# A change to a kernel

A Trainium2 kernel in Tile. Each change is traced through the code before it is run; then its result is given, and at the end why.

## The inputs

From the reference program:

~~~python
D_MODEL = 1024
BATCH = 1
SEQ = 512
DEPTH = 1
FOX_HEADS = 8
FOX_HEAD_DIM = 64
FOX_WIDTH = FOX_HEADS * FOX_HEAD_DIM
DIFF_HEADS = 4
DIFF_QK_DIM = 64
DIFF_V_DIM = 2 * DIFF_QK_DIM
DIFF_WIDTH = DIFF_HEADS * DIFF_V_DIM
BRANCH_WIDTH = 512
N_BRANCHES = 2
BLOCK_Q = 128
ROPE_THETA = 10000.0
NORM_EPS = 1e-6
SUBLN_EPS = 1e-5
SPLIT_SIZES = [
    FOX_WIDTH,
    FOX_WIDTH,
    FOX_WIDTH,
    FOX_HEADS,
    FOX_WIDTH,
    DIFF_HEADS * 2 * DIFF_QK_DIM,
    DIFF_HEADS * 2 * DIFF_QK_DIM,
    DIFF_WIDTH,
    DIFF_WIDTH,
    N_BRANCHES * D_MODEL,
]
N_IN = sum(SPLIT_SIZES)
SPLIT_POINTS = [int(v) for v in np.cumsum(SPLIT_SIZES)[:-1]]
MEM_LEN = 256
A_HEADS = 8
A_HEAD_DIM = 64
A_WIDTH = A_HEADS * A_HEAD_DIM
MOBA_BLOCK = 256
MOBA_TOPK = 3
Q_BLOCK = 128
G_HEADS = 4
G_WIDTH = D_MODEL - A_WIDTH
G_HEAD_V = G_WIDTH // G_HEADS
G_KEY_WIDTH = G_WIDTH // 2
G_HEAD_K = G_KEY_WIDTH // G_HEADS
G_GATE_RANK = 16
G_GATE_NORM = 16.0
G_CHUNK = 64
X_HEADS = 4
def setup_inputs(seed=0):
    out = dict(first_inputs(seed))
    for name, value in second_inputs(seed + 1).items():
        if name != "x":
            out[name + "_2"] = value
    return out
def setup_inputs(seed=0):
    import zlib
    import numpy as np
    out = dict(_drawn_inputs(seed))
    spreads = {}
    factors = {'b_gate_2': 3.925,
     'g_norm_2': 4.151,
     'norm_xattn_2': 8.0,
     'norm_mem_2': 8.0,
     'norm_mlp_2': 6.568}
    for name, (base, spread) in spreads.items():
        noise = np.random.default_rng([zlib.crc32(name.encode()), seed]).standard_normal(out[name].shape)
        drawn = base * np.exp(spread * noise) if base else spread * noise
        out[name] = __import__('jax').numpy.asarray(drawn.astype(out[name].dtype))
    for name, factor in factors.items():
        out[name] = (out[name] * factor).astype(out[name].dtype)
    return out
~~~

## The kernel

This version passes the check below. Parts that the changes do not touch are left out, as marked.

~~~python
import math
from contextlib import ExitStack
import numpy as np
import concourse.bass as bass
import concourse.tile as tile
from concourse import mybir
from concourse._compat import with_exitstack
from concourse.masks import make_identity
F32 = mybir.dt.float32
F32R = mybir.dt.float32r
U8 = mybir.dt.uint8
AF = mybir.ActivationFunctionType
# ... lines 13 to 15 left out
P = 128
T = 512
D = 1024
NT = T // P
# ... lines 20 to 24 left out
class Event:
    def __init__(self):
        self.at = None
class Weave:
    def __init__(self, tc):
        self.tc, self.nc = tc, tc.nc
        self.now, self.last = 0.0, None
        self.streams = []
# ... lines 33 to 39 left out
    def mm(self, o, lhsT, rhs, start, stop):
        self.nc.tensor.matmul(o, lhsT, rhs, start=start, stop=stop)
        n, m = o.free_size(), o.partition_size()
        if rhs.dtype == F32R:
            self._chain(max(n * 0.4219, 107 if m > 64 else 53))
        else:
            self._chain(4 * max(n * 0.4219, 53))
    def mm3(self, o, lh, ll, rh, rl, start, stop):
        self.mm(o, lh, rh, start, False)
        self.mm(o, lh, rl, False, False)
        self.mm(o, ll, rh, False, stop)
    def transpose(self, o, i, ident):
        self.nc.tensor.transpose(o, i, ident)
        self._chain(109)
    def add(self, gen, first=False):
        item = [gen, 0.0, None]
        self.streams.insert(0, item) if first else self.streams.append(item)
    def run(self):
        while self.streams:
            soonest = None
            for item in list(self.streams):
                gen, at, ev = item
                if ev is not None:
                    if ev.at is None:
                        continue
                    at = ev.at
                if at <= self.now:
                    try:
                        y = next(gen)
                        item[1], item[2] = (0.0, y) if isinstance(y, Event) else (self.now + (y or 0.0), None)
                    except StopIteration:
                        self.streams.remove(item)
                    break
# ... lines 73 to 78 stand in the diff
def two_block_kernel(ctx: ExitStack, tc: tile.TileContext, a: dict, out: bass.AP):
    nc = tc.nc
    x_in = a["x"][0]
    w_in, w_branch, w_out = a["w_in"][0], a["w_branch"][0], a["w_out"][0]
# ... lines 83 to 90 stand in the diff
    ps_acc = ctx.enter_context(tc.tile_pool(name="ps_acc", bufs=4, space=PSUM))
    ps = ctx.enter_context(ExitStack())
    ps_att = ps.enter_context(tc.tile_pool(name="ps_att", bufs=1, space=PSUM))
    pe = Weave(tc)
    def acc_bank():
        return ps_acc.tile([P, 512], F32, tag="acc", name="acc")
    def sc_bank():
        return ps_att.tile([P, 512], F32, tag="sc", name="sc", bufs=2)
    def tp_bank():
        return ps_att.tile([P, 512], F32, tag="tp", name="tp")
    def av_bank():
        return ps_att.tile([P, 512], F32, tag="av", name="av")
    ident = const.tile([P, P], F32, name="ident")
# ... lines 104 to 113 left out
    def ev(name):
        return events.setdefault(name, Event())
    def done(name, after=0.0):
        ev(name).at = pe.now + after
    def split(h, l, src, scale=None):
        hf = h.bitcast(F32)
        if scale is None:
            nc.scalar.copy(h, src)
            nc.vector.tensor_tensor(l, src, hf, op=ALU.subtract)
        else:
            nc.scalar.activation(h, src, AF.Copy, scale=scale)
            nc.vector.scalar_tensor_tensor(l, src, scale, hf, op0=ALU.mult, op1=ALU.subtract)
    def pair(pool, shape, tag, bufs=1):
        h = pool.tile(shape, F32R, tag=tag + "_h", name=tag + "_h", bufs=bufs)
        l = pool.tile(shape, F32R, tag=tag + "_l", name=tag + "_l", bufs=bufs)
        return h, l
    queue, loaded = [], []
    AHEAD = 2
    LAT1, LATO, LATP = 4500.0, 4000.0, 4000.0
    def load_w(src):
        k, c = src.shape[0] // P, src.shape[1]
        raw = wts.tile([P, k * c], F32, tag="raw", name="raw", bufs=3)
        nc.sync.dma_start(raw.rearrange("p (k c) -> p k c", c=c), src.rearrange("(k p) c -> p k c", p=P))
        wh = wts.tile([P, k * c], F32R, tag="wh", name="wh")
        wl = wts.tile([P, k * c], F32R, tag="wl", name="wl")
        split(wh, wl, raw)
        loaded.append(tuple(z.rearrange("p (k c) -> p k c", c=c) for z in (wh, wl)))
    def ahead(n):
        while len(loaded) < n and queue:
# ... lines 143 to 146 left out
    class ProjT:
        def __init__(self, srcT, src, evac, need=(), name=None, lat=None, n=T, bank=None, parts=None):
            self.srcT, self.evac, self.need, self.name, self.lat, self.n = srcT, evac, need, name, lat or LATP, n
            self.kts = src.shape[0] // P
            cw = 1024 // self.kts
            self.blocks = [src[:, c:c + cw] for c in range(0, src.shape[1], cw)]
            self.cw, self.bank = cw, bank
            queue.extend(self.blocks)
        def part(self, acc, w, c, lo, hi):
            (xh, xl), (wh, wl) = self.srcT, w
            for k in range(self.kts):
                pe.mm3(acc[:, lo:hi], wh[:, k, c], wl[:, k, c], xh[:, k, lo:hi], xl[:, k, lo:hi],
                       k == 0, k == self.kts - 1)
                yield 0
        def run(self):
            for e in self.need:
                yield ev(e)
            m = 0
            for _ in self.blocks:
                w = next_w()
                for j in range(self.cw // P):
                    acc = (self.bank or acc_bank)()
                    yield from self.part(acc, w, slice(j * P, j * P + P), 0, self.n)
                    self.evac(m, acc[:, :self.n])
                    if self.name:
                        done(self.name if len(self.blocks) * self.cw == P else f"{self.name}{m}", self.lat)
                    m += 1
    class LateT:
        def __init__(self, jobs, first, last):
            self.jobs, self.first, self.last = jobs, first, last
# ... lines 177 to 191 left out
    class ProjN:
        def __init__(self, srcT, src, evac, need=(), tiles=None, name=None, nt=NT, depth=2, cut=0, knead=None,
                     kts=None, lat=2500.0):
            self.srcT, self.evac, self.need, self.tiles = srcT, evac, need, tiles
            self.name, self.nt, self.lat, self.cut, self.knead = name, nt, lat, cut, knead or {}
            self.n = src.shape[0] // (2 * P)
            self.flat = self.n - depth
            self.kts = kts or range(0, 2 * self.n, 2)
            queue.extend(src[k * P:(k + 2) * P, :] for k in self.kts)
# ... lines 201 to 242 left out
    class Do:
        def __init__(self, f):
            self.run = f
    def stream(jobs):
        for j in jobs:
            yield from j.run()
# ... lines 249 to 262 left out
    def gain(pool, ap, bufs=2):
# ... lines 264 to 266 left out
    def norm_t(pool, src, g, dst, t, name, lat, gap=1700.0, parts=None):
        xn = pool.tile([P, D], F32, tag="xn", name="xn", bufs=2)
        rs = rstd_of(parts or [sumsq(src, xn)])
        for c in (slice(0, 512), slice(512, D)):
            nc.vector.scalar_tensor_tensor(xn[:, c], src[:, c], rs, g[:, c], op0=ALU.mult, op1=ALU.mult)
        yield lat
        for k0 in range(0, 8, 4):
            tp = tp_bank()
            for k in range(4):
                pe.transpose(tp[:, k * P:k * P + P], xn[:, (k0 + k) * P:(k0 + k + 1) * P], ident)
            s = slice(t * P, t * P + P)
            split(dst[0][:, k0:k0 + 4, s], dst[1][:, k0:k0 + 4, s], tp.rearrange("p (k s) -> p k s", s=P))
            yield gap
        done(f"{name}{t}", 700.0)
# ... lines 281 to 292 stand in the diff
            return self.pool.tile([P, T], dtype, tag=tag, name=tag, bufs=2)
        def o(self, tag="o", bufs=2):
            return self.pool.tile([P, T], F32, tag=tag, name=tag, bufs=bufs)
        def gate(self, z):
            th = self.wk("th")
            nc.scalar.activation(th, z, AF.Tanh, scale=0.5)
            zg = self.pool.tile([P, T], F32, tag="zg", name="zg", bufs=self.zg_bufs)
            nc.vector.scalar_tensor_tensor(zg, th, 1.0, z, op0=ALU.add, op1=ALU.mult)
            return zg
        def probs(self, s, n, window):
            p = self.wk("p")
            m = small.tile([P, 1], F32, tag="m", name="m")
            nc.vector.tensor_tensor_reduce(out=p[:, :n], in0=s[:, :n], in1=window, scale=1.0, scalar=HUGE,
                                           op0=ALU.add, op1=ALU.min, accum_out=m)
            sm = small.tile([P, 1], F32, tag="sm", name="sm")
            nc.scalar.activation(p[:, :n], p[:, :n], AF.Exp, bias=m, scale=-1.0, accum_out=sm)
# ... lines 309 to 319 stand in the diff
            qs = slice(i * P, i * P + P)
            if extra is not None:
                pe.mm(s[:, :n], extra[0], extra[1][:, :n], True, False)
            pe.mm(s[:, :n], q[0][part, qs], k[0][part, :n], extra is None, False)
# ... lines 324 to 351 stand in the diff
        def log_sigmoid(self, zs, shape):
            nas = [self.wk("na")[:shape[0], :shape[1]] for _ in zs]
            for z, na in zip(zs, nas):
# ... lines 355 to 359 left out
                nc.vector.scalar_tensor_tensor(z, z, 0.0, na, op0=ALU.min, op1=ALU.subtract)
        def head_norms(self, os, gsc, zgs, dst, k0, eps, name):
            lns = []
            for o in os:
                sq = self.wk("sq")
                nc.scalar.activation(sq, o, AF.Square)
                sh, sl = pair(self.pool, [P, T], "sqs")
                split(sh, sl, sq)
                yield 6500.0
                ms = sc_bank()
                pe.mm(ms, ones, sh, True, False)
                pe.mm(ms, ones, sl, False, True)
                ln = self.wk("ln")
                nc.scalar.activation(ln, ms, AF.Ln, bias=eps)
                lns.append(ln)
            for h, (o, ln, zg) in enumerate(zip(os, lns, zgs)):
# ... lines 376 to 378 left out
                split(dst[0][:, k0 + h, :], dst[1][:, k0 + h, :], o)
            done(name, 7000.0)
        def qk_evac(self, store, tag, scale):
            def f(n, acc):
                t = (self.qk(tag + "_h"), self.qk(tag + "_l"))
# ... lines 384 to 392 stand in the diff
                if nxt > i and any(ev(e).at is None or ev(e).at > pe.now for e in w["need"]):
                    break
                for e in w["need"]:
                    yield ev(e)
                with tc.high_priority():
# ... lines 398 to 433 stand in the diff
    mixT = pair(big, [P, 8, T], "mixT")
    def cols(base, t, n=1):
        return w_in[:, base + P * t:base + P * (t + n)]
    def cols2(base, t, n=1):
        return w_in2[:, base + P * t:base + P * (t + n)]
# ... lines 439 to 450 stand in the diff
            xt = n1.tile([P, D], F32, tag="xt", name="xt", bufs=4)
            nc.sync.dma_start(xt, x_in[t * P:t * P + P, :])
            xts.append(xt)
            if t == 0:
                g = gain(n1, a["g_pre"])
# ... lines 456 to 464 stand in the diff
        att = Att(a1, 8, 4)
        wf = a1.tile([P, 8, 8], F32, name="wf")
        nc.scalar.dma_start(wf, w_in[:, 1536:1544].rearrange("(k p) c -> p k c", p=P))
        wfh, wfl = pair(a1, [P, 8, 8], "wfs")
        split(wfh, wfl, wf)
        bf = a1.tile([8, 1], F32, name="bf")
        nc.scalar.dma_start(bf, a["b_forget"].rearrange("o h -> h o"))
        selr = a1.tile([P, 8], F32, name="selr")
        nc.scalar.dma_start(selr, a["c_sel"])
        sel = a1.tile([P, 8], F32R, name="sel")
        nc.vector.tensor_copy(sel, selr)
        crow = a1.tile([P, T], F32R, name="crow")
        nc.vector.memset(crow.bitcast(F32), 0.0)
        def forget():
            fs = sc_bank()
            for k in range(8):
                pe.mm3(fs[:8, :], wfh[:, k, :], wfl[:, k, :], hT[0][:, k, :], hT[1][:, k, :], k == 0, k == 7)
# ... lines 482 to 516 left out
        def rope_evac(store, tag, scale):
            def f(n, acc):
                raw, sw = att.wk("raw"), att.wk("sw")
# ... lines 520 to 542 left out
        qs, ks, zgs, dq, dk, dz = [], [], [], [], [], []
        def fox_qk(t):
            need = [f"foxs{t - 2}"] if t > 1 else []
            return [ProjT(hT, cols(0, t), att.qk_evac(qs, "q", -0.125), need, f"q{t}"),
                    ProjT(hT, cols(512, t), att.qk_evac(ks, "k", None), need, f"k{t}")]
        def fox_z(t):
            return [ProjT(hT, cols(1544, t), lambda n, acc: zgs.append(att.gate(acc)), name=f"z{t}")]
        jobs = [Do(forget)] + fox_qk(0) + fox_z(0) + fox_qk(1) + [Do(bias_rows)] + fox_z(1) + fox_z(2) + fox_z(3)
        jobs += fox_qk(2) + fox_qk(3)
        def diff_qk(h):
            need = [f"foxs{h + 2}"] if h < 2 else [f"diffs{h - 2}"]
            return [ProjT(hT, cols(2056, h), rope_evac(dq, "q", -0.125), need, f"dq{h}", 12000.0),
                    ProjT(hT, cols(2568, h), rope_evac(dk, "k", None), need, f"dk{h}", 12000.0)]
# ... lines 556 to 565 stand in the diff
                t = tgp.tile([P, T], F32, tag="tg", name="tg", bufs=5)
                nc.scalar.activation(t, acc, AF.Tanh, scale=0.5)
# ... lines 568 to 570 left out
        def b_evac(b, m0):
            def f(n, acc):
                t = th[b, m0 + n]
                nc.vector.scalar_tensor_tensor(t, t, 1.0, acc, op0=ALU.add, op1=ALU.mult)
                if b == 1:
                    nc.gpsimd.tensor_tensor(t, t, th[0, m0 + n], op=ALU.add)
                    split(mT[0][:, m0 + n, :], mT[1][:, m0 + n, :], t, 0.5)
            return f
        def gates(c, b):
            return [ProjT(hT, cols(4104 + 1024 * b, 2 * c, 2), g_evac(b, 2 * c))]
        def branch(b, c, need=()):
# ... lines 582 to 588 stand in the diff
            u = {"need": [f"q{t}", f"k{t}", "crow"], "n": 128 * (i + 1)}
            part = slice(64 * (h % 2), 64 * (h % 2) + 64)
            def scores():
                s, n = att.scores(qs[t], ks[t], part, i, (sel[:, h:h + 1].to_broadcast([P, P]), crow))
                if h % 2 and i == NT - 1:
                    done(f"foxs{t}")
# ... lines 595 to 610 stand in the diff
        def diff_unit(h, i, os=[]):
            u = {"need": [f"dq{h}", f"dk{h}"] + ["fox3"] * (h + i == 0), "n": 128 * (i + 1) + 300}
            def scores():
                pr = []
                for b in range(2):
                    s, n = att.scores(dq[h], dk[h], slice(64 * b, 64 * b + 64), i)
                    pr.append(att.probs(s, n, win[:, T - n:]))
                if i == NT - 1:
                    done(f"diffs{h}")
                (p1, r1), (p2, r2) = pr
# ... lines 621 to 637 stand in the diff
        mT += pair(m1, [P, 8, T], "mT")
        gp = gain(m1, a["g_post"])
        gn = gain(m1, a["norm_mix_2"])
        ys = [m1.tile([P, D], F32, tag="y", name="y", bufs=4) for _ in range(NT)]
        xts, yss = {}, {}
        def y_norm(t, y):
            yn = m1.tile([P, D], F32, tag="xn", name="yn", bufs=2)
            rs = rstd_of(yss[t])
            for c, e in ((slice(0, 512), nc.gpsimd), (slice(512, D), nc.vector)):
                nc.vector.scalar_tensor_tensor(yn[:, c], y[:, c], rs, gp[:, c], op0=ALU.mult, op1=ALU.mult)
                e.tensor_tensor(y[:, c], yn[:, c], xts[t][:, c], op=ALU.add)
            nc.scalar.dma_start(x1[t * P:t * P + P, :], y)
            yield from norm_t(m1, y, gn, hT, t, "h2_", 11000.0, 1800.0)
        def y_evac(c):
            def f(t, acc):
                s = slice(512 * c, 512 * c + 512)
                yss.setdefault(t, []).append(sumsq(acc, ys[t][:, s]))
                nc.scalar.copy(ys[t][:, s], acc)
                if c == 1:
                    xts[t] = m1.tile([P, D], F32, tag="xt", name="xt", bufs=1)
                    nc.scalar.dma_start(xts[t], x_in[t * P:t * P + P, :])
                    pe.add(y_norm(t, ys[t]), True)
            return f
        jobs = branch(1, 0, ["dn1"])
        for c in range(1, 4):
# ... lines 663 to 670 stand in the diff
    tgs.close()
    with tc.tile_pool(name="a2", bufs=1) as a2:
        att = Att(a2, 8, 4)
        gn2 = a2.tile([P, 1], F32, name="gn2")
        nc.scalar.dma_start(gn2, a["g_norm_2"].rearrange("o e -> e o"))
        nc.vector.tensor_scalar(gn2, gn2, 0.5, None, op0=ALU.mult)
        eps6 = a2.tile([P, 1], F32, name="eps6")
        nc.vector.memset(eps6, 1e-6)
        msk = a2.tile([P, 8, P], U8, name="msk")
        for i in range(2):
            mraw = att.wk("mraw")
            nc.scalar.dma_start(mraw, a["c_lvl"][:, 512 * i:512 * i + 512])
            nc.vector.tensor_copy(msk[:, 4 * i:4 * i + 4, :], mraw.rearrange("p (l c) -> p l c", c=P))
        wg = att.wk("wg")[:, :P].rearrange("p (k c) -> p k c", c=16)
        nc.scalar.dma_start(wg, w_in2[:, 2560:2576].rearrange("(k p) c -> p k c", p=P))
        wgh, wgl = pair(a2, [P, 8, 16], "wgs")
        split(wgh, wgl, wg)
        wu = att.wk("wu")[:16, :256]
        nc.scalar.dma_start(wu, a["w_gate_up_2"][0])
        wuh, wul = pair(a2, [16, 256], "wus")
        split(wuh, wul, wu)
        bg = a2.tile([P, 2], F32, name="bg")
        nc.scalar.dma_start(bg, a["b_gate_2"][0].rearrange("(t p) -> p t", p=P))
        qg, kg, bc, tots, tot2s, zgs = [], [], [], [], [], []
        def decays():
            keep = att.wk("keep")
            nc.vector.memset(keep, 1.0)
            nc.vector.memset(keep.rearrange("p (a b) -> p a b", b=P)[:, :, 0:1], 0.0)
            yield ev("h2_3")
            gl = sc_bank()
            for k in range(8):
                pe.mm3(gl[:16, :], wgh[:, k, :], wgl[:, k, :], hT[0][:, k, :], hT[1][:, k, :], k == 0, k == 7)
                yield 0
            gls = pair(a2, [P, T], "sqs")
            glh, gll = gls[0][:16, :], gls[1][:16, :]
            split(glh, gll, gl[:16, :])
            yield 2500.0
            zs = []
            for t in range(2):
                s = sc_bank()
                c = slice(t * P, t * P + P)
                pe.mm3(s, wuh[:, c], wul[:, c], glh, gll, True, True)
                z = att.wk("za")
                nc.vector.tensor_scalar(z, s, bg[:, t:t + 1], None, op0=ALU.add)
                zs.append(z)
                yield 0
            att.log_sigmoid(zs, (P, T))
            for t in range(2):
                b = a2.tile([P, T], F32, name=f"bc{t}")
                nc.vector.tensor_tensor_scan(b, keep, zs[t], 0.0, op0=ALU.mult, op1=ALU.add)
# ... lines 721 to 754 left out
        def gla_scores():
            for t in range(2):
                for h in (2 * t, 2 * t + 1):
                    at = a2.tile([P, NT, P], F32, tag="at", name="at", bufs=4)
# ... lines 759 to 761 left out
            pend = []
            for i, (t, l, w) in enumerate(todo):
                for e in (f"qg{t}", f"kg{t}", f"b{t}"):
                    yield ev(e)
                while len(pend) < 2 and i + len(pend) < len(todo) and todo[i + len(pend)][0] == t:
                    _, l2, w2 = todo[i + len(pend)]
                    pend.append(level(t, w2) if w2 else (None, 0.0))
                dd, at = pend.pop(0)
# ... lines 770 to 774 left out
        def across(t):
            q, k, b = qg[t], kg[t], bc[t]
            e1, e2 = att.wk("e1"), att.wk("e2")
# ... lines 778 to 787 left out
            nc.scalar.activation(e2[:, P:2 * P], b[:, P:2 * P], AF.Exp, scale=-1.0 / 16, bias=tots[t][:, 1:2])
            nc.scalar.activation(e2[:, 2 * P:3 * P], b[:, 2 * P:3 * P], AF.Exp, scale=1.0 / 16)
            nc.scalar.activation(e2[:, 3 * P:], b[:, 3 * P:], AF.Exp, scale=1.0 / 16, bias=tots[t][:, 2:3])
            nc.gpsimd.tensor_tensor(e2[:, :2 * P], e2[:, :2 * P], k[:, :2 * P], op=ALU.mult)
            nc.vector.tensor_tensor(e2[:, 2 * P:], e2[:, 2 * P:], q[:, 2 * P:], op=ALU.mult)
            done(f"gla{t}", 6000.0)
            return e1, e2
        def gla_out():
            yield ev("levels")
            es = [across(t) for t in range(2)]
            os = []
            for h in range(4):
# ... lines 800 to 805 stand in the diff
                    pe.mm(s1[:, i * P:i * P + P], e1[part, i * P:i * P + P], e1[part, (i + 1) * P:(i + 2) * P], True, True)
                for i in range(2):
                    pe.mm(s2[:, i * 256:i * 256 + 256], e2[part, i * P:i * P + P], e2[part, 2 * P:], True, True)
                split(*att.pts(0, 0, NT, 1, 1), ats[h])
                split(*att.pts(0, 1, 2, 2, 2), s1.rearrange("p (b u c) -> p b u c", u=2, c=P)[:, :, 0, :])
# ... lines 811 to 827 stand in the diff
            part = slice(64 * (h % 2), 64 * (h % 2) + 64)
            def scores():
                if i == 0:
                    for g in ([0, 1] if h == 0 else [h + 1] if h < 7 else []):
                        wns[g] = att.wk("wn")
                        nc.scalar.dma_start(wns[g], bass.AP(rows.tensor, rows.offset + g * P * NWIN + 127,
                                                            [[NWIN - 1, P], [1, T]]))
                s, n = att.scores(qs[t], ks[t], part, i)
                if h % 2 and i == NT - 1:
                    done(f"mobas{t}")
# ... lines 838 to 856 stand in the diff
            return [ProjT(hT, cols2(0, t), att.qk_evac(qs, "q", -0.125), need, f"mq{t}"),
                    ProjT(hT, cols2(512, t), att.qk_evac(ks, "k", None), need, f"mk{t}")]
        def gqk(t):
            return [ProjT(hT, cols2(1536, t), gl_evac(qg, ["q_h", "k_h"][t], 0.125), name=f"qg{t}"),
                    ProjT(hT, cols2(1792, t), gl_evac(kg, ["q_l", "k_l"][t], 1.0), name=f"kg{t}")]
# ... lines 862 to 874 stand in the diff
        pe.run()
    vps.close()
    xres = ctx.enter_context(tc.tile_pool(name="xres", bufs=1)).tile([P, NT, D], F32, name="xres")
    nc.scalar.dma_start(xres, x1.rearrange("(t p) d -> p t d", p=P))
    def add_res(pool, g, name, lat, gap):
        parts = {}
        def evac(c):
            def f(t, acc):
                y = xres[:, t, 512 * c:512 * c + 512]
                nc.vector.tensor_tensor(y, acc, y, op=ALU.add)
                parts.setdefault(t, []).append(sumsq(y, acc))
# ... lines 886 to 889 left out
    with ExitStack() as xa:
# ... lines 891 to 893 left out
        with tc.tile_pool(name="x2n", bufs=1) as x2n:
# ... lines 895 to 902 left out
            def vx_evac(c):
                def f(t, acc):
                    s = slice(512 * c, 512 * c + 512)
                    split(vx[0][:, t, s], vx[1][:, t, s], acc)
# ... lines 907 to 910 left out
            jobs = [Do(out2[0].rest), out2[1]]
            jobs.append(ProjT(memT, w_xkv[:, :D], lambda n, acc: split(kx[0][:, n, :], kx[1][:, n, :], acc),
                              ["mem0", "mem1"], "kx", n=256))
            jobs += [ProjN(memT, w_xkv[:, D + 512 * c:D + 512 * c + 512], vx_evac(c), nt=2, name=f"vx{c}") for c in range(2)]
            pe.add(mem_norms())
            pe.add(stream(jobs))
# ... lines 917 to 922 stand in the diff
                    qx[h] = pair(x2, [P, 2, T], "qx", bufs=2)
                split(qx[h][0][:, n, :], qx[h][1][:, n, :], acc, 1.0 / 16)
            return f
        def cross_unit(h, i):
            u = {"need": [f"qx{h}_1"] + [f"h3_{t}" for t in range(4)], "n": 256}
            qi = slice(i * P, i * P + P)
            def scores():
                q = qx[h]
                s = sc_bank()
                for d in range(2):
                    pe.mm3(s[:, :256], q[0][:, d, qi], q[1][:, d, qi], kx[0][:, 2 * h + d, :], kx[1][:, 2 * h + d, :],
                           d == 0, d == 1)
                if i == NT - 1:
                    done(f"cxs{h}")
                m = small.tile([P, 1], F32, tag="m", name="m")
                nc.vector.tensor_reduce(m, s[:, :256], axis=mybir.AxisListType.X, op=ALU.max, negate=True)
                p = x2.tile([P, 256], F32, tag="px", name="px", bufs=3)
                sm = small.tile([P, 1], F32, tag="sm", name="sm")
                nc.scalar.activation(p, s[:, :256], AF.Exp, bias=m, accum_out=sm)
                r = small.tile([P, 1], F32, tag="r", name="r")
# ... lines 943 to 949 stand in the diff
                tp = tp_bank()
# ... lines 951 to 958 stand in the diff
                    for j in range(2):
                        pe.mm3(av, vx[0][:, j, c], vx[1][:, j, c], pt[0][:, j, :], pt[1][:, j, :], j == 0, j == 1)
                    split(mixT[0][:, 2 * h + d, :], mixT[1][:, 2 * h + d, :], av)
                    if d == 0:
                        yield 1800.0
                done(f"cx{h}")
                done(f"cxo{h}", 3000.0)
            u["scores"], u["turn"] = scores, turn
            if i == NT - 1:
                u["out"] = out
            return u
        jobs = [ProjT(hT, w_xq[:, 256 * h:256 * h + 256], q_evac(h),
                      [f"h3_{t}" for t in range(4)] + ([f"cxs{h - 2}"] if h > 1 else []), f"qx{h}_") for h in range(4)]
        gml = gain(x2, a["norm_mlp_2"], bufs=1)
# ... lines 973 to 979 stand in the diff
    ps_up = ctx.enter_context(tc.tile_pool(name="ps_up", bufs=4, space=PSUM))
    with tc.tile_pool(name="f2", bufs=1) as f2:
        gf = gain(f2, a["norm_final_2"].rearrange("(o d) -> o d", o=1), bufs=1)
        uT = pair(f2, [P, 16, T], "uT")
        def up_bank():
            return ps_up.tile([P, 512], F32, tag="up", name="up")
        def u_evac(m):
            def f(n, acc):
# ... lines 988 to 990 left out
                split(uT[0][:, m, :], uT[1][:, m, :], r)
# ... lines 992 to 1009 left out
        jobs = []
# ... lines 1011 to 1057 left out
~~~

## The check

Each version is built for the chip and then run in the instruction-level simulator with its race detector on. The run must end, and the outputs must be finite and agree with the reference within bounds. A version can fail by a data race, a semaphore race, a deadlock, NaN or inf, wrong values, a read of memory that it has not written, or a refusal by the build. The simulator fills memory that was never written with NaN and refuses most reads of bytes that still belong to an earlier tile. Tile gives a tile its slot at its first write; tiles of one tag take their slots in the order in which the code first writes them, while other ready work may be reordered; a deadlock over slots is found when the kernel is built.

## Change 1, to the kernel above

~~~diff
--- before.py
+++ after.py
@@ -73,6 +73,7 @@
                 soonest = at if soonest is None else min(soonest, at)
             else:
                 assert soonest is not None, "streams wait for each other"
+                assert self.now < 4e6
                 IDLE.append((self.now, soonest - self.now))
                 self.now = soonest
 @with_exitstack
@@ -83,8 +84,9 @@
     w_in2, w_out2 = a["w_in_2"][0], a["w_out_2"][0]
     w_xq, w_xkv, w_xo = a["w_xq_2"][0], a["w_xkv_2"][0], a["w_xo_2"][0]
     w_up, w_down = a["w_up_2"][0], a["w_down_2"][0]
+    WB = 3
     const = ctx.enter_context(tc.tile_pool(name="const", bufs=1))
-    wts = ctx.enter_context(tc.tile_pool(name="wts", bufs=4))
+    wts = ctx.enter_context(tc.tile_pool(name="wts", bufs=WB))
     big = ctx.enter_context(tc.tile_pool(name="big", bufs=1))
     small = ctx.enter_context(tc.tile_pool(name="small", bufs=8))
     dram = ctx.enter_context(tc.tile_pool(name="dram", bufs=1, space=DRAM))
@@ -281,12 +283,14 @@
     class Att:
         def __init__(self, pool, wk_bufs, zg_bufs):
             self.pool, self.wk_bufs, self.zg_bufs = pool, wk_bufs, zg_bufs
-            self.ptt = pair(pool, [P, 1664], "pt")
+            self.ptt = pair(pool, [P, 2560], "pt")
+            self.free = [0, 1]
         def pts(self, j, i, nj=1, step=1, istep=0, w=P):
             return [bass.AP(z.tensor, z.offset + 384 * j + P * i, [list(z.ap[0]), [384 * step + P * istep, nj], [1, w]])
                     for z in self.ptt]
-        def row(self, j):
-            return [z[:, 512 * j:512 * j + T - P * j] for z in self.ptt]
+        def row(self, j, b):
+            o = 2048 - 384 * j if b else 512 * j
+            return [z[:, o:o + T - P * j] for z in self.ptt]
         def wk(self, name="wk"):
             return self.pool.tile([P, T], F32, tag="wk", name=name, bufs=self.wk_bufs)
         def qk(self, tag, dtype=F32R):
@@ -309,11 +313,17 @@
             r = small.tile([P, 1], F32, tag="r", name="r")
             nc.vector.reciprocal(r, sm)
             return p, r
-        def transposed(self, p, i):
+        def transposed(self, p, i, b):
             tp = tp_bank()
             for j in range(i + 1):
-                pe.transpose(tp[:, j * P:j * P + P], p[:, j * P:j * P + P], ident)
-            split(*self.pts(0, i, i + 1), tp[:, :(i + 1) * P].rearrange("p (j s) -> p j s", s=P))
+                k = i - j if b else j
+                pe.transpose(tp[:, k * P:k * P + P], p[:, j * P:j * P + P], ident)
+            if b:
+                pts = [bass.AP(z.tensor, z.offset + 2048 - 384 * i, [list(z.ap[0]), [512, i + 1], [1, P]])
+                       for z in self.ptt]
+            else:
+                pts = self.pts(0, i, i + 1)
+            split(*pts, tp[:, :(i + 1) * P].rearrange("p (j s) -> p j s", s=P))
         def scores(self, q, k, part, i, extra=None):
             n = (i + 1) * P
             s = sc_bank()
@@ -324,28 +334,29 @@
             pe.mm(s[:, :n], q[0][part, qs], k[1][part, :n], False, False)
             pe.mm(s[:, :n], q[1][part, qs], k[0][part, :n], False, True)
             return s, n
-        def values64(self, v, h, u):
+        def values64(self, v, h, u, b):
             part = slice(64 * (h % 2), 64 * (h % 2) + 64)
             av = av_bank()
-            vv = v.rearrange("p t (h c) -> p t h c", c=P)
+            vv = [z.rearrange("p (h c) -> p h c", c=P)[:, h, :] for z in v]
             for j in range(NT):
                 c = slice(j * P, T)
-                ph, pl = self.row(j)
+                ph, pl = self.row(j, b)
                 if j == 0:
-                    pe.mm(av, vv[:, 0, h, :], ph, True, False)
-                pe.mm(av[:64, c], vv[:, j, h, :64], pl, False, False)
+                    pe.mm(av, vv[0], ph, True, False)
+                pe.mm(av[:64, c], vv[j][:, :64], pl, False, False)
                 if j > 0:
-                    pe.mm(av[:, c], vv[:, j, h, :], ph, False, j == NT - 1)
+                    pe.mm(av[:, c], vv[j], ph, False, j == NT - 1)
+            self.free.append(b)
             lo = self.wk("lo")
             nc.scalar.copy(lo[:64, :], av[64:, :])
             nc.vector.tensor_tensor(u[part, :], av[:64, :], lo[:64, :], op=ALU.add)
-        def values128(self, v, h):
+        def values128(self, v, h, b):
             av = av_bank()
             for j in range(NT):
                 c = slice(j * P, T)
                 e = slice(h * P, h * P + P)
-                e2 = slice(512 + h * P, 512 + h * P + P)
-                pe.mm3(av[:, c], v[:, j, e], v[:, j, e2], *self.row(j), j == 0, j == NT - 1)
+                pe.mm3(av[:, c], v[0][:, j, e], v[1][:, j, e], *self.row(j, b), j == 0, j == NT - 1)
+            self.free.append(b)
             o = self.o()
             nc.scalar.copy(o, av)
             return o
@@ -384,9 +395,15 @@
                 split(t[0], t[1], acc, scale)
                 store.append(t)
             return f
-    def attention(units, ahead_of):
+    def attention(free, units, ahead_of, behind):
         lat1 = lambda u: LAT1 + 4.0 * u["n"]
-        pend, nxt, out = [], 0, None
+        pend, nxt, out, b = [], 0, None, None
+        def finish():
+            o, at, b, _ = out
+            yield max(0.0, at - pe.now)
+            for e in o.get("vneed", ()):
+                yield ev(e)
+            yield from o["out"](b) or ()
         for i, u in enumerate(units):
             while nxt < len(units) and nxt <= i + ahead_of:
                 w = units[nxt]
@@ -398,36 +415,30 @@
                     pend.append((w["scores"](), pe.now + lat1(w)))
                 nxt += 1
                 yield 0
-            if out is not None:
-                o, at = out
-                yield max(0.0, at - pe.now)
-                for e in o.get("vneed", ()):
-                    yield ev(e)
-                yield from o["out"]() or ()
+            if out is not None and (i - out[3] > behind or "out" in u):
+                yield from finish()
                 out = None
                 yield 0
             st, at = pend.pop(0)
             yield max(0.0, at - pe.now)
-            for e in u.get("tneed", ()):
-                yield ev(e)
+            if b is None:
+                while not [z for z in free if z or "keep0" not in u or ev(u["keep0"]).at]:
+                    yield 300.0
+                b = max(free) if "keep0" in u else free[0]
+                free.remove(b)
             with tc.high_priority():
-                u["turn"](st)
+                u["turn"](st, b)
             if "out" in u:
-                out = (u, pe.now + LATO)
+                out, b = (u, pe.now + LATO, b, i), None
             yield 0
-        if out is not None:
-            o, at = out
-            yield max(0.0, at - pe.now)
-            for e in o.get("vneed", ()):
-                yield ev(e)
-            yield from o["out"]() or ()
+        yield from finish()
     def v64_evac(v):
         def f(t, acc):
-            vv = v[0][:, t, :].rearrange("p (h c) -> p h c", c=P)
+            vv = v[t].rearrange("p (h c) -> p h c", c=P)
             split(vv[:, :, :64], vv[:, :, 64:], acc.rearrange("p (h c) -> p h c", c=64))
         return f
     def v128_evac(v):
-        return lambda t, acc: split(v[0][:, t, :512], v[0][:, t, 512:], acc)
+        return lambda t, acc: split(v[0][:, t, :], v[1][:, t, :], acc)
     rows = dram.tile([8, P, NWIN], F32, name="rows")
     x1 = dram.tile([T, D], F32, name="x1")
     hT = pair(big, [P, 8, T], "hT")
@@ -439,12 +450,13 @@
     def sub(z, k0, n):
         return z[0][:, k0:k0 + n, :], z[1][:, k0:k0 + n, :]
     vps = ctx.enter_context(ExitStack())
-    vpool = vps.enter_context(tc.tile_pool(name="vpool", bufs=1))
-    def new_v():
-        return vpool.tile([P, NT, 1024], F32R, tag="v", name="v", bufs=1)
+    vt = vps.enter_context(tc.tile_pool(name="vpool", bufs=1)).tile([P, NT, 1024], F32R, name="v")
+    v1 = [mixT[t // 2][:, 4 + 2 * (t % 2):6 + 2 * (t % 2), :].rearrange("p a b -> p (a b)") for t in range(NT)]
+    v2 = vt[:, :, :512], vt[:, :, 512:]
+    v3 = sub(mixT, 0, 4)
+    v4 = [vt[:, t, :] for t in range(NT)]
     tgs = ctx.enter_context(ExitStack())
     tgp = tgs.enter_context(tc.tile_pool(name="tgp", bufs=1))
-    va, vb = [], []
     with tc.tile_pool(name="n1", bufs=2) as n1:
         xts = []
         for t in range(NT):
@@ -456,9 +468,8 @@
         def first_norms():
             for t in range(NT):
                 yield from norm_t(n1, xts[t], g, hT, t, "h1_", lat=6000.0 if t == 0 else 1000.0, gap=1200.0)
-        va.append(new_v())
         pe.add(first_norms())
-        pe.add(stream([ProjN(hT, w_in[:, 1024:1536], v64_evac(va), tiles=[f"h1_{t}" for t in range(NT)],
+        pe.add(stream([ProjN(hT, w_in[:, 1024:1536], v64_evac(v1), tiles=[f"h1_{t}" for t in range(NT)],
                              name="va", depth=4)]))
         pe.run()
     with tc.tile_pool(name="a1", bufs=1) as a1:
@@ -556,10 +567,6 @@
         def diff_z(h):
             need = [f"fox{h + 1}"] if h < 3 else ["dn0"]
             return [ProjT(hT, cols(3592, h), lambda n, acc: dz.append(att.gate(acc)), need, name=f"dz{h}")]
-        def take_vb():
-            vb.append(new_v())
-            return
-            yield
         th = {}
         def g_evac(b, m0):
             def f(n, acc):
@@ -582,7 +589,7 @@
             return [ProjT(sub(mixT, 4 * b, 4), w_branch[b][:, 256 * c:256 * c + 256], b_evac(b, 2 * c), need,
                           name=f"br{b}{c}_")]
         jobs += diff_qk(0) + diff_z(0) + diff_qk(1)
-        jobs += [Do(take_vb), ProjN(hT, w_in[:, 3080:3592], v128_evac(vb), ["fox3"], name="vb")]
+        jobs += [ProjN(hT, w_in[:, 3080:3592], v128_evac(v2), name="vb")]
         jobs += diff_z(1) + gates(0, 0) + diff_qk(2) + diff_z(2) + gates(0, 1) + diff_qk(3) + diff_z(3) + branch(0, 0)
         def fox_unit(h, i, us={}):
             t = h // 2
@@ -595,16 +602,16 @@
                 p, r = att.probs(s, n, win[:, T - n:])
                 nc.vector.tensor_scalar(p[:, :n], p[:, :n], r, None, op0=ALU.mult)
                 return p
-            def out():
+            def out(b):
                 if h % 2 == 0:
                     us[t] = att.o()
-                att.values64(va[0], h, us[t])
+                att.values64(v1, h, us[t], b)
                 if h % 2:
                     z = us[t]
                     nc.vector.tensor_tensor(z, z, zgs[t], op=ALU.mult)
                     split(mixT[0][:, t, :], mixT[1][:, t, :], z, 0.5)
                     done(f"fox{t}")
-            u["scores"], u["turn"] = scores, lambda p: att.transposed(p, i)
+            u["scores"], u["turn"] = scores, lambda p, b: att.transposed(p, i, b)
             if i == NT - 1:
                 u["out"], u["vneed"] = out, ["va", f"z{t}"]
             return u
@@ -621,17 +628,17 @@
                 nc.vector.tensor_scalar(p2[:, :n], p2[:, :n], r2, lam, op0=ALU.mult, op1=ALU.mult)
                 nc.vector.scalar_tensor_tensor(p1[:, :n], p1[:, :n], r1, p2[:, :n], op0=ALU.mult, op1=ALU.subtract)
                 return p1
-            def out():
-                os.append(att.values128(vb[0], h))
+            def out(b):
+                os.append(att.values128(v2, h, b))
                 done(f"diff{h}")
                 if h % 2:
                     pe.add(att.head_norms(os[h - 1:h + 1], gs, dz[h - 1:h + 1], mixT, 3 + h, eps5, f"dn{h // 2}"), True)
-            u["scores"], u["turn"] = scores, lambda p: att.transposed(p, i)
+            u["scores"], u["turn"] = scores, lambda p, b: att.transposed(p, i, b)
             if i == NT - 1:
                 u["out"], u["vneed"] = out, ["vb", f"dz{h}"] + ([f"dn{h // 2 - 1}"] if h > 1 else [])
             return u
-        pe.add(attention([fox_unit(h, i) for h in range(8) for i in range(NT)], 2))
-        pe.add(attention([diff_unit(h, i) for h in range(4) for i in range(NT)], 1))
+        pe.add(attention(att.free, [fox_unit(h, i) for h in range(8) for i in range(NT)], 2, 1))
+        pe.add(attention(att.free, [diff_unit(h, i) for h in range(4) for i in range(NT)], 1, 1))
         pe.add(stream(jobs))
         pe.run()
     with tc.tile_pool(name="m1", bufs=1) as m1:
@@ -663,8 +670,7 @@
             jobs += gates(c, 0) + gates(c, 1) + branch(0, c) + branch(1, c)
         for c in range(2):
             jobs.append(ProjN(mT, w_out[:, 512 * c:512 * c + 512], y_evac(c), knead={3: "br13_1"}, depth=4 * c))
-        vg, va = [new_v()], []
-        jobs.append(ProjN(hT, w_in2[:, 2048:2560], v128_evac(vg), tiles=[f"h2_{t}" for t in range(NT)],
+        jobs.append(ProjN(hT, w_in2[:, 2048:2560], v128_evac(v3), tiles=[f"h2_{t}" for t in range(NT)],
                           name="vg", depth=4))
         pe.add(stream(jobs))
         pe.run()
@@ -800,6 +806,9 @@
                 t = h // 2
                 e1, e2 = es[t]
                 yield ev(f"gla{t}")
+                while 0 not in att.free:
+                    yield 300.0
+                att.free.remove(0)
                 part = slice(64 * (h % 2), 64 * (h % 2) + 64)
                 s1, s2 = sc_bank(), sc_bank()
                 for i in (0, 2):
@@ -811,17 +820,13 @@
                 split(*att.pts(0, 2, 2, 1, 0, 256), s2.rearrange("p (b c) -> p b c", c=256))
                 yield 4000.0
                 yield ev("vg")
-                os.append(att.values128(vg[0], h))
+                os.append(att.values128(v3, h, 0))
                 done(f"go{h}")
                 yield 0
                 if h % 2:
                     yield ev(f"rg{t}_1")
                     yield from att.head_norms(os[h - 1:], gn2, zgs[h - 1:h + 1], mixT, 3 + h, eps6, f"gn{t}")
         qs, ks = [], []
-        def take_va():
-            va.append(new_v())
-            return
-            yield
         def moba_unit(h, i, us={}, wns={}):
             t = h // 2
             u = {"need": [f"mq{t}", f"mk{t}"] + ["rows"] * (h + i == 0), "n": 128 * (i + 1)}
@@ -838,19 +843,19 @@
                 p, r = att.probs(s, n, wns[h][:, T - n:])
                 nc.vector.tensor_scalar(p[:, :n], p[:, :n], r, None, op0=ALU.mult)
                 return p
-            def out():
+            def out(b):
                 if h % 2 == 0:
                     us[t] = att.o("mo", 1)
-                att.values64(va[0], h, us[t])
+                att.values64(v4, h, us[t], b)
                 if h % 2:
                     split(mixT[0][:, t, :], mixT[1][:, t, :], us[t])
                     done(f"moba{t}")
                     done(f"mo{t}", 2500.0)
-            u["scores"], u["turn"] = scores, lambda p: att.transposed(p, i)
-            if h + i == 0:
-                u["tneed"] = ["go3"]
+            u["scores"], u["turn"] = scores, lambda p, b: att.transposed(p, i, b)
+            if i == 0:
+                u["keep0"] = "go3"
             if i == NT - 1:
-                u["out"], u["vneed"] = out, ["mva"]
+                u["out"], u["vneed"] = out, ["mva"] + ["go3"] * (h == 1)
             return u
         def mq(t):
             need = ["gla1"] if t == 1 else [f"mobas{t - 2}"] if t > 1 else []
@@ -862,13 +867,13 @@
         def rg(t):
             return [ProjT(hT, cols2(2576, 2 * t, 2), lambda n, acc: zgs.append(att.gate(acc)), name=f"rg{t}_")]
         jobs = [Do(decays)] + gqk(0) + gqk(1) + mq(0) + rg(0) + rg(1) + mq(1)
-        jobs += [Do(take_va), ProjN(hT, w_in2[:, 1024:1536], v64_evac(va), ["go3"], name="mva")]
+        jobs += [ProjN(hT, w_in2[:, 1024:1536], v64_evac(v4), name="mva")]
         jobs += mq(2) + mq(3)
         out2 = [ProjN(mixT, w_out2[:, 512 * c:512 * c + 512], None, cut=0 if c else 3, depth=4 * c, kts=[4, 6, 0, 2],
                       need=["gn0", "gn1"]) for c in range(2)]
         out2[0].knead = {2: "mo1", 3: "mo3"}
         jobs.append(Do(out2[0].first))
-        pe.add(attention([moba_unit(h, i) for h in range(8) for i in range(NT)], 2))
+        pe.add(attention(att.free, [moba_unit(h, i) for h in range(8) for i in range(NT)], 2, 1))
         pe.add(gla_out())
         pe.add(gla_scores())
         pe.add(stream(jobs))
@@ -917,6 +922,7 @@
             pe.run()
         x2 = xa.enter_context(tc.tile_pool(name="x2b", bufs=1))
         qx, pts = {}, {}
+        free = [0, 1]
         def q_evac(h):
             def f(n, acc):
                 if n == 0:
@@ -943,7 +949,7 @@
                 nc.vector.reciprocal(r, sm)
                 nc.vector.tensor_scalar(p, p, r, None, op0=ALU.mult)
                 return p
-            def turn(p):
+            def turn(p, b):
                 if i == 0:
                     pts[h] = pair(x2, [P, 2, T], "ptx", bufs=2)
                 pt = pts[h]
@@ -951,8 +957,9 @@
                 for j in range(2):
                     pe.transpose(tp[:, j * P:j * P + P], p[:, j * P:j * P + P], ident)
                 split(pt[0][:, :, qi], pt[1][:, :, qi], tp[:, :256].rearrange("p (j s) -> p j s", s=P))
-            def out():
+            def out(b):
                 pt = pts[h]
+                free.append(b)
                 for d in range(2):
                     av = av_bank()
                     c = slice(256 * h + d * P, 256 * h + d * P + P)
@@ -973,7 +980,7 @@
         ro = add_res(x2, gml, "h4_", 4500.0, 1000.0)
         res = [ProjN(mixT, w_xo[:, 512 * c:512 * c + 512], ro(c), knead={} if c else {1: "cxo1", 2: "cxo2", 3: "cxo3"},
                      depth=4 * c) for c in range(2)]
-        pe.add(attention([cross_unit(h, i) for h in range(4) for i in range(NT)], 2))
+        pe.add(attention(free, [cross_unit(h, i) for h in range(4) for i in range(NT)], 2, 1))
         pe.add(stream(jobs + res))
         pe.run()
     ps.close()
~~~

### Trace

1. The hunks in order.
   - `assert self.now < 4e6`: build-time bound only.
   - `WB = 3`: pool `wts` goes from 4 to 3 buffers. Tags `wh` and `wl` take the pool default; `raw` has its own `bufs=3`.
   - `Att`: `ptt` grows from 1664 to 2560 columns and holds two triangles; `free = [0, 1]`; `row`, `transposed`, `values64` and `values128` take `b`.
   - `attention`: takes `free` and `behind`, has `finish()`, and defers `out`.
   - Evacuations index `v[t]`, or `v[0]` and `v[1]`. `v1` lies in `mixT` rows 4..7, `v3` in `mixT` rows 0..3, `v2` and `v4` in one tile `vt`.
   - Removed: `take_vb`, `take_va`, the `fox3` need on `vb`, the `go3` need on `mva`, and `tneed`.
   - GLA takes and returns triangle 0. MoBA gains `keep0` and a `go3` vneed at `h == 1`. Cross attention gets its own `free`.

2. The two triangles: do they overlap? For b=0, `512*j` gives rows [0,512), [512,896), [1024,1280), [1536,1664). For b=1, `2048 - 384*j` gives [2048,2560), [1664,2048), [1280,1536), [896,1024). These are disjoint and fill 2560 columns exactly. The write with b=1 and i=3 starts at 2048-1152=896 and steps 512: 896, 1408, 1920, 2432. Block k holds j=3-k. Row 0 column 3 is 2048+384=2432 (k=3, j=0), and row 2 column 3 is 1280+128=1408 (k=1, j=2). With i=0 it is 2048. The addresses agree.

3. `free` in `attention`: can a triangle be overwritten before its values are read? Fox head 0 takes 0 at unit 0, and unit 3 sets `out`. At unit 4, `4 - 3 > 1` is false, so head 1 takes 1. At unit 5, `finish()` runs head 0, and `self.free.append(b)` comes after the matmuls are traced. Unit 8 then takes 0. The last head is closed by the final `yield from finish()`. Inside `finish`, `b` is a local unpacked from `out`, so the outer `b` stays intact. No overwrite.

4. `v1` in `mixT` rows 4..7: t=0 gives `mixT[0][:, 4:6]`, t=3 gives `mixT[1][:, 6:8]`, each 1024 wide, as `(h c)` with c=128 and 8 heads requires. Can `head_norms` write rows 4.. while fox still reads? Diff unit 0 needs `fox3`, which is set after the values of head 7 are traced; `dn0` comes later. Ordered.

5. `v2` has its own tile `vt`, so dropping the `fox3` need leaves no shared bytes with `v1`. `v4` overwrites `vt` in `a2`, after `a1` traced all reads of `v2`; Tile orders the write behind them. `v3` fills `mixT` rows 0..3 in a job that follows `branch(0, 3)` in the same sequential stream. MoBA writes row 0 first at head 1, whose `vneed` includes `go3`, set after the last `values128(v3, h, 0)`. Closed.

6. `keep0`: could GLA and MoBA wait on each other? MoBA head 0 sees [0,1] and takes 1, or takes 1 from [1]. Head 1 at unit 4 finds 1 still held by the deferred head 0. It loops on `yield 300.0` until `go3`. GLA needs only triangle 0, `levels`, `gla{t}`, `vg` and `rg{t}_1`; the `rg` jobs stand before `mq(2)`, the first job that needs `mobas0`. GLA reaches `go3`, so head 1 goes on with 0. The pending wk tiles at this stall are three `p` and two `wn`, the same number as at the former stall at unit 0. No cycle is added.

7. Cross attention: `ptx` has 2 buffers. Head 1's first turn uses the second, head 0's `out` is traced at unit 5, and head 2 writes at unit 8. Ordered.

8. `wts`: how many weight tiles must be alive at once? `ProjN` queues `src[k * P:(k + 2) * P, :]`: for K=1024, `self.n = 4` blocks of [256, 512], each one `wh` and one `wl` of 1024 columns. `self.flat = self.n - depth`. The job for `va` has `depth=4`, so flat is 0, and it has `tiles=[f"h1_{t}"...]`, one event per token tile. The loop body is left out, but each block is queued once, so a block cannot be loaded again for a later tile.

9. What order does `depth=4` mean? `y_evac` uses `depth=4 * c`: c=0 (flat 4) carries `knead` on k, hence block by block; c=1 (flat 0) finishes tile by tile, so that `y_norm` starts per tile. The `va` job waits on `h1_0`, then `h1_1`, and so on. Tile by tile, tile 0 reads w0, w1, w2, w3, and tile 3 reads w0 again at the end. All four pairs are live together; the former `bufs=4` equals that number exactly.

10. With three slots: w0, w1 and w2 take slots 0, 1 and 2. w3's first write, in `split(wh, wl, raw)`, must wait for the release of w0, which depends on tile 3's matmul with w0. `self._chain` follows each `mm`; its body is left out, yet its name and the time model point to a kept PE order, in which tile 0 with w3 precedes tile 3 with w0. The Trainium skill's TensorE page states that matmuls start and complete in program order. So w3 waits for tile 3's w0 matmul, which stands behind tile 0's w3 matmul, which waits for w3. This is a cycle over slots in the first phase, and again in `vg` and the `c=1` output projections.

11. Could another order close it? A skewed order that retires w0 before w3 is written would need tile 3's w0 product before tile 0 completes, which sits ill with per-tile events from `first_norms`. The unseen body leaves some doubt.

12. Space: `ptt` adds 896*4*2 = 7168 bytes per partition; `wts` loses 2*4096 = 8192. The net falls, so no refusal for space.

13. Forecast: the triangles, the moved value tiles and the free list close by their addresses and events. The shrunken weight pool does not: `depth=4` jobs appear to hold four weight pairs in three slots, a cycle on every schedule that would be met at the build.

Verdict before the run: it deadlocks (chance of passing: 27 in 100).

### Result

The version deadlocked.

~~~text
DeadlockException: Deadlock detected!
Tile wh_184 (needed by I-186, InstTensorCopy from kernel.py::123) is waiting for a slot of tag 'wh' (without tag= or offset=, a tile's tag is its name) of pool 'wts' (bufs=3); all of that tag's slots are held by wh_153, wh_159, wh_165.
Tile raw_435 (needed by I-436, InstDMACopy from kernel.py::138) is waiting for a slot of tag 'raw' (without tag= or offset=, a tile's tag is its name) of pool 'wts' (bufs=3); all of that tag's slots are held by raw_182, raw_423, raw_429.
If the tiles on a line above must be live at the same time, raise bufs= for their tag or give some of them another tag.
  line 1061, in kernel: with tile.TileContext(nc) as tc:
~~~

## Trying a fix

Step 10 found it: the fourth weight `wh_184` waits while `wh_153`, `wh_159` and `wh_165` hold all three slots. `WB = 3` set it off; four must live. Step 12's saving then disappears, so `raw`, whose line is a consequence, drops to one buffer to pay for `ptt`.

~~~diff
--- before.py
+++ after.py
@@ -85,5 +85,5 @@
     w_xq, w_xkv, w_xo = a["w_xq_2"][0], a["w_xkv_2"][0], a["w_xo_2"][0]
     w_up, w_down = a["w_up_2"][0], a["w_down_2"][0]
-    WB = 3
+    WB = 4
     const = ctx.enter_context(tc.tile_pool(name="const", bufs=1))
     wts = ctx.enter_context(tc.tile_pool(name="wts", bufs=WB))
@@ -135,5 +135,5 @@
     def load_w(src):
         k, c = src.shape[0] // P, src.shape[1]
-        raw = wts.tile([P, k * c], F32, tag="raw", name="raw", bufs=3)
+        raw = wts.tile([P, k * c], F32, tag="raw", name="raw", bufs=1)
         nc.sync.dma_start(raw.rearrange("p (k c) -> p k c", c=c), src.rearrange("(k p) c -> p k c", p=P))
         wh = wts.tile([P, k * c], F32R, tag="wh", name="wh")
~~~

Four slots of `wh` and `wl` hold w0 to w3, as before the change. Against the passing kernel, `ptt` adds 7168 bytes per partition and `raw` gives back 8192, so space should fit. A single `raw` is released once `split` has read it, which adds no cycle in load order. The remaining risk is a fault in the shared triangles or moved value tiles that this deadlock hid. Chance of passing: 82 in 100.

The patched version passed the check.

The run confirms that four slots for `wh` and `wl` with one `raw` buffer build and pass; it was not made on a chip. The patch cures the fault for the check. It gives up the smaller weight pool and two `raw` buffers. `WB = 4` with three `raw` buffers was not run, so no run shows that the space required lowering `raw`. The shared triangles and moved value tiles stay.

## Why change 1 failed

The rule, from the message: tiles that must be live together need a slot each, from the `bufs` of their tag or from another tag. A job with `self.flat = 0` owes each earlier block to later token tiles while the first tile still asks for the fourth. Before the change, the default `bufs=4` of `wts` protected it. That the `wh` tiles named are those of `va` is likely, from the low ids; the message names no job, and the loop that applies `flat` is left out.

On a chip. The build stops while the instructions are being ordered, so no program exists and nothing reaches a chip.

The trace in hindsight. Steps 8 to 10 decided it, and the result settles step 11's doubt: no skewed order saved the version. Steps 9 to 11 rest on the left-out `ProjN` loop and the unseen body of `_chain`.

Step 9 has a false inference: "c=0 (flat 4) carries `knead` on k, hence block by block". In that `y_evac` job both c=0 and c=1 carry `knead={3: "br13_1"}`, so it does not tell the two orders apart; `depth=4 * c` does.

Step 10's "again in `vg`" and the c=1 output projections were not tried with three slots, since the build stopped first. The triangle addresses of step 2 and the 7168 and 8192 bytes of step 12 recount correctly. The patched version showed no second fault.

To carry over. When a change lowers `bufs` of a shared weight pool, count for each job the blocks that stay live together. A job that finishes tile by tile over all its K blocks (here four, with `depth=4`) needs one slot per block.
